# A change to a kernel

A Trainium2 kernel in Tile. Each change is traced through the code before it is run; then its result is given, and at the end why.

## The inputs

From the reference program:

~~~python
D_MODEL = 1024
BATCH = 1
SEQ = 256
DEPTH = 2
D_BRANCH = 512
M_HEADS = 4
M_HEAD_DIM = D_BRANCH // M_HEADS
M_CHUNK = 64
M_CONV = 4
R_BLOCKS = 8
R_BLOCK_DIM = D_BRANCH // R_BLOCKS
R_CONV = 4
R_C = 8.0
A_HEADS = 8
A_HEAD_DIM = D_BRANCH // A_HEADS
IDX_HEADS = 8
IDX_DIM = 64
TOPK_MAX = 256
Q_BLOCK = 128
ROPE_THETA = 10000.0
D_FF = 3 * D_MODEL
FFN_CONV = 3
EPS = 1e-6
IN_SPLITS = (
    2 * D_BRANCH,
    D_BRANCH,
    D_BRANCH,
    M_HEADS,
    M_HEADS,
    D_BRANCH,
    D_BRANCH,
    D_BRANCH,
    D_BRANCH,
    D_BRANCH,
    IDX_HEADS * IDX_DIM,
    IDX_DIM,
    IDX_HEADS,
    3 * D_MODEL,
)
N_IN = sum(IN_SPLITS)
DEPTH_2 = 1
D_MIX = 2 * D_MODEL
D_SSD = D_MIX // 2
D_SC = D_MIX - D_SSD
SSD_HEADDIM = 64
SSD_HEADS = D_SSD // SSD_HEADDIM
SSD_GROUPS = 4
SSD_HPG = SSD_HEADS // SSD_GROUPS
SSD_STATE = 128
SSD_CONV = 4
D_XBC = D_SSD + 2 * SSD_GROUPS * SSD_STATE
CHUNK = 128
SC_GROUPS = 16
SC_CONV = 3
N_META = 16
META_PAD = CHUNK - N_META
def setup_inputs(seed=0):
    out = dict(first_inputs(seed))
    for name, value in second_inputs(seed + 1).items():
        if name != "x":
            out[name + "_2"] = value
    return out
def setup_inputs(seed=0):
    import zlib
    import numpy as np
    out = dict(_drawn_inputs(seed))
    spreads = {}
    factors = {'mlstm_i_bias': 64.0,
     'rglru_b_a': 7.557,
     'rglru_b_x': 3.866,
     'ssd_norm_2': 10.044,
     'sc_norm_2': 11.072,
     'router_group_b_2': 24.818,
     'router_expert_b_2': 39.574,
     'norm_final_2': 8.067,
     'mlstm_conv_b': 2.917,
     'mlstm_norm': 2.784,
     'ssd_conv_b_2': 3.128,
     'norm_ffn_2': 7.451}
    for name, (base, spread) in spreads.items():
        noise = np.random.default_rng([zlib.crc32(name.encode()), seed]).standard_normal(out[name].shape)
        drawn = base * np.exp(spread * noise) if base else spread * noise
        out[name] = __import__('jax').numpy.asarray(drawn.astype(out[name].dtype))
    for name, factor in factors.items():
        out[name] = (out[name] * factor).astype(out[name].dtype)
    return out
~~~

## The kernel

This version passes the check below. Parts that the changes do not touch are left out, as marked.

~~~python
from contextlib import ExitStack
import concourse.bass as bass
import concourse.tile as tile
from concourse import mybir
from concourse._compat import with_exitstack
F32 = mybir.dt.float32
F32R = mybir.dt.float32r
I32 = mybir.dt.int32
BF16 = mybir.dt.bfloat16
AF = mybir.ActivationFunctionType
ALU = mybir.AluOpType
AX = mybir.AxisListType
PSUM = bass.MemoryType.PSUM
T = 256
NM = 16
TT2 = T + NM
D = 1024
KD = 8
EPS = 1e-6
BIG = 1e30
AHEAD = 1000
URGENT = 3000
FIRST = 1000000
ROOT_AT = 1
def dram(ap, offset, dims):
    return bass.AP(tensor=ap.tensor, offset=ap.offset + offset, ap=dims)
@with_exitstack
def tile_two_blocks(ctx: ExitStack, tc: tile.TileContext, I, out, dbg=None):
    nc = tc.nc
    V, S, G, PE = nc.vector, nc.scalar, nc.gpsimd, nc.tensor
    dbg = dbg or {}
    cp = ctx.enter_context(tc.tile_pool(name="cp", bufs=1))
    pp = ctx.enter_context(tc.tile_pool(name="pp", bufs=4, space=PSUM))
    pb = ctx.enter_context(tc.tile_pool(name="pb", bufs=4, space=PSUM))
    sp = ctx.enter_context(tc.tile_pool(name="sp", bufs=2))
    rings = {"raw": [], "whi": [], "wlo": []}
    def open_ring(stack, name, raw, split):
        pool = stack.enter_context(tc.tile_pool(name=name, bufs=1, reuse_waits="tile"))
        for tag, n in (("raw", raw), ("whi", split), ("wlo", split)):
            rings[tag] += [(pool, name + tag, n)] * n
    def ring_tile(tag, cols_, dt):
        pool, name, n = rings[tag].pop(0)
        rings[tag].append((pool, name, n))
        return pool.tile([128, cols_], dt, name=name, bufs=n)
    def close_ring(name):
        for tag in rings:
            rings[tag] = [r for r in rings[tag] if r[1] != name + tag]
    def raw_tile():
        return ring_tile("raw", 2048, F32)
    def split_tiles():
        return ring_tile("whi", 1024, F32R), ring_tile("wlo", 1024, F32R)
    def bank():
        return pp.tile([128, 512], F32, name="mm")
    def cbank():
        return pb.tile([128, 512], F32, name="big")
    def long_sum():
        return [cbank().rearrange("p (m t) -> p m t", m=2) for _ in range(4)]
    def dump(name, ap):
        if name in dbg:
            nc.sync.dma_start(dbg[name], ap)
    X = cp.tile([128, KD, TT2], F32, name="X")
    open_ring(ctx, "ra", 3, 4)
    c0 = ExitStack()
    hp_ = c0.enter_context(tc.tile_pool(name="hp", bufs=1))
    hh = hp_.tile([128, KD, TT2], F32R, name="hh")
    hl = hp_.tile([128, KD, TT2], F32R, name="hl")
    rw = c0.enter_context(tc.tile_pool(name="rw", bufs=4, reuse_waits="tile"))
    def raw4(dt=F32):
        return rw.tile([128, 4 * TT2], dt, name="rw")
    c1 = ExitStack()
    c1p = c1.enter_context(tc.tile_pool(name="c1p", bufs=1))
    ld_stack = ExitStack()
    ld = ld_stack.enter_context(tc.tile_pool(name="ld", bufs=2))
    with tc.tile_pool(name="ini", bufs=1) as ini:
        ji = ini.tile([128, 256], I32, name="ji")
        ident = cp.tile([128, 128], F32, name="ident")
# ... lines 77 to 79 left out
        quarter = cp.tile([128, 128], F32, name="quarter")
        V.memset(quarter, 0.25 / D)
        warm = cp.tile([128, 1], F32, name="warm")
        eps_c = cp.tile([128, 3], F32, name="eps_c")
# ... lines 84 to 86 left out
        rs = cp.tile([128, TT2], F32, name="rs")
        V.memset(rs[:, 0:NM], 1.0)
        ge = ini.tile([128, 256], F32, name="ge")
        V.tensor_scalar(ge, ji, 0.0, None, op0=ALU.is_ge)
        mask_t = c1p.tile([128, 256], F32, name="mask_t")
        V.tensor_scalar(mask_t, ge, 0.5, 2 * BIG, op0=ALU.subtract, op1=ALU.mult)
        vis = []
        for qt in range(2):
            le = ini.tile([128, 256], F32, name=f"le{qt}")
            V.tensor_scalar(le, ji, 128.0 * qt, None, op0=ALU.is_le)
            vq = c1p.tile([128, 128 * (qt + 1)], F32, name=f"vis{qt}")
            V.tensor_scalar(vq, le[:, :128 * (qt + 1)], 1.0, BIG, op0=ALU.subtract, op1=ALU.mult)
            vis.append(vq)
        zero = cp.tile([128, TT2], F32, name="zero")
        V.memset(zero, 0.0)
        kT = c1p.tile([128, 4, T], F32, name="kT")
        kiT = c1p.tile([128, T], F32, name="kiT")
        vext = c1p.tile([128, 2, 4, 130], F32, name="vext")
        V.memset(vext[:, :, :, 128:130], 1.0)
    def mm3(o, wh, wl, xh, xl, start, stop, skip=False):
        PE.matmul(o, lhsT=wh, rhs=xh, start=start, stop=False, skip_group_check=skip)
        PE.matmul(o, lhsT=wh, rhs=xl, start=False, stop=False, skip_group_check=skip)
        PE.matmul(o, lhsT=wl, rhs=xh, start=False, stop=stop, skip_group_check=skip)
    def split(hi, lo, src):
        S.activation(hi, src, AF.Copy)
        V.tensor_tensor(lo, src, hi.bitcast(F32), op=ALU.subtract)
    def wload(src, a, b):
        raw = raw_tile()
        v = raw[:, :a * b].rearrange("p (a b) -> p a b", a=a)
        with tc.high_priority(offset=AHEAD):
            nc.sync.dma_start(v, src)
        return v
    def wsplit(v, a, b):
        hi, lo = split_tiles()
        h = hi[:, :a * b].rearrange("p (a b) -> p a b", a=a)
        l = lo[:, :a * b].rearrange("p (a b) -> p a b", a=a)
        with tc.high_priority(offset=AHEAD):
            split(h, l, v)
        return h, l
    def cols(w, c0, n, r0=0, k=KD):
        return w[r0:r0 + 128 * k, c0:c0 + n].rearrange("(k p) c -> p k c", p=128)
    def normed(k, n0, n1):
        return hh[:, k, n0:n1], hl[:, k, n0:n1]
    def proj(w, c0, consume, n0=NM, n1=TT2, per_k=None, x=normed, bank=bank):
        raw = wload(cols(w, c0, 256), KD, 256)
        wide = n1 - n0 > T
        if wide:
            outs = [bank()[:, :n1 - n0] for _ in range(2)]
        else:
            ps = bank().rearrange("p (m t) -> p m t", m=2)[:, :, :n1 - n0]
            outs = [ps[:, 0], ps[:, 1]]
        ws = {}
        def step(m, k):
            if m not in ws:
                ws[m] = wsplit(raw[:, :, 128 * m:128 * m + 128], KD, 128)
            mm3(outs[m], ws[m][0][:, k], ws[m][1][:, k], *x(k, n0, n1),
                k == 0 and (m == 0 or wide), k == KD - 1, skip=True)
        if per_k:
            for k in range(KD):
                for m in range(2):
                    step(m, k)
                per_k(k)
            for m in range(2 if wide else 0):
                consume(m, outs[m])
        else:
            for m in range(2):
                for k in range(KD):
                    step(m, k)
                if wide:
                    consume(m, outs[m])
        if not wide:
            consume(ps)
    def plain(k):
        pass
    def load_few(parts, n):
        raw = raw_tile()[:, :KD * n].rearrange("p (k c) -> p k c", k=KD)
        c = 0
        for w, c0, m in parts:
            nc.sync.dma_start(raw[:, :, c:c + m], cols(w, c0, m))
            c += m
        hi, lo = (t.rearrange("p (k r c) -> p k r c", k=KD, c=n) for t in split_tiles())
        split(hi, lo, raw[:, :, None, :].to_broadcast([128, KD, 128 // n, n]))
        return (hi.rearrange("p k r c -> p k (r c)"), lo.rearrange("p k r c -> p k (r c)"))
    def proj_few(parts, n, n0, n1, x=normed):
        wh, wl = load_few(parts, n)
        ps = bank()[:, :n1 - n0]
        for k in range(KD):
            mm3(ps, wh[:, k], wl[:, k], *x(k, n0, n1), k == 0, k == KD - 1)
        return ps
    def proj_tok(w, c0, consume):
        ps = [bank(), bank()]
        for c in range(2):
            raw = wload(cols(w, c0, 512, 512 * c, 4), 4, 512)
            for j in range(2):
                wh, wl = wsplit(raw[:, 2 * j:2 * j + 2], 2, 512)
                for tt in range(2):
                    for i in range(2):
                        k = 4 * c + 2 * j + i
                        ts = slice(NM + 128 * tt, NM + 128 * tt + 128)
                        PE.matmul(ps[tt], lhsT=hh[:, k, ts], rhs=wh[:, i], start=k == 0, stop=False)
                        PE.matmul(ps[tt], lhsT=hh[:, k, ts], rhs=wl[:, i], start=False, stop=False)
                        PE.matmul(ps[tt], lhsT=hl[:, k, ts], rhs=wh[:, i], start=False, stop=k == KD - 1)
        for tt in range(2):
            consume(tt, ps[tt])
    def down_step(acc, w2, first, last, rh, rl, done=None):
        raw = wload(w2, 2, 1024)
        ws = [wsplit(raw[:, i:i + 1], 1, 1024) for i in range(2)]
        pairs = [(0, 1), (2, 3), (4, 5), (6, 7)] if last else [range(KD)]
        for p, pair in enumerate(pairs):
            for i in range(2):
                for m in pair:
                    ms = slice(128 * m, 128 * m + 128)
                    mm3(acc[m // 2][:, m % 2], ws[i][0][:, 0, ms], ws[i][1][:, 0, ms], rh[:, i], rl[:, i],
                        first and i == 0 and m % 2 == 0, last and i == 1, skip=True)
            if last:
                if p:
# ... lines 203 to 208 left out
    def flush(keep=0):
        while len(later) > keep:
            f, *a = later.pop(0)
            f(*a)
    def defer(*call):
        flush()
        later.append(call)
    def defer_more(*call):
        later.append(call)
    chains = []
    def tick(n=2):
        for c in chains[:n]:
            if next(c, "end") == "end":
                chains.remove(c)
    def finish(c):
        while c in chains:
            if next(c, "end") == "end":
                chains.remove(c)
    def warm_root(f=AF.Ln):
        tc.keep_in_program_order(S.activation(warm, eps_c[:, 2:3], f))
    def square_sum(ps, lo=NM, hi=TT2, g=None, start=True):
        n = hi - lo
        sums = []
        @urgent
        def step(k):
            if k % 2 == 0:
                sums.append(sp.tile([128, 2, T], F32, name="sq", bufs=2)[:, :, :n])
            if g is not None:
                S.activation(sums[-1][:, k % 2], X[:, k, lo:hi], AF.Square, scale=g[:, k:k + 1])
            elif k % 2:
                S.activation(sums[-1], X[:, k - 1:k + 1, lo:hi], AF.Square)
            if k % 2 and k > 1:
                V.tensor_tensor(sums[0], sums[0], sums.pop(), op=ALU.add)
        def total():
            for i in range(2):
                PE.matmul(ps, lhsT=quarter, rhs=sums[0][:, i], start=start and i == 0, stop=i == 1,
                          skip_group_check=True)
        return step, total
    def at_step(n, f):
        return lambda k: f() if k == n else None
    def inv_root_cols(o, v, add=EPS / 4):
        q, z = (sp.tile([128, 2], F32, name=nm)[:, :v.shape[1]] for nm in ("cq", "cz"))
        S.activation(q, v, AF.Sqrt, bias=eps_c[:, 0:1])
        V.reciprocal(o, q)
        V.scalar_tensor_tensor(z, v, add, o, op0=ALU.add, op1=ALU.mult)
        V.tensor_tensor(z, z, q, op=ALU.add)
        V.reciprocal(o, z)
    def urgent(f):
        def g(*a, **k):
            with tc.high_priority(offset=URGENT):
                return f(*a, **k)
        return g
    def inv_root(o, v, add=EPS / 4, bias=0):
        n = v.shape[1]
        q = sp.tile([128, T], F32, name="rq", bufs=1)[:v.shape[0], :n]
        S.activation(q, v, AF.Ln, bias=eps_c[:v.shape[0], bias:bias + 1])
        S.activation(q, q, AF.Exp, scale=-0.5)
        V.scalar_tensor_tensor(o, v, add, q, op0=ALU.add, op1=ALU.mult)
        V.tensor_tensor(o, o, q, op=ALU.mult)
        V.tensor_scalar(o, o, -0.25, 0.75, op0=ALU.mult, op1=ALU.add)
        V.tensor_tensor(o, o, q, op=ALU.mult)
    def scale_split(g, lo=NM, hi=TT2, ks=range(KD)):
        for k in ks:
            hn = sp.tile([128, T], F32, name="hn", bufs=4)[:, :hi - lo]
            V.scalar_tensor_tensor(hn, X[:, k, lo:hi], g[:, k:k + 1], rs[:, lo:hi], op0=ALU.mult, op1=ALU.mult)
            split(hh[:, k, lo:hi], hl[:, k, lo:hi], hn)
    def scaling(g, k0, n=4):
        def step(k):
            if (k + 1) % (KD // n) == 0:
                scale_split(g, ks=[k0 + k // (KD // n)])
        return step
    class RawSplit:
        def __init__(self, g, before=0):
            self.g, self.lo = g, NM - before
            self.h, self.l = ([raw4(F32R)[:, :4 * (T + before)].rearrange("p (k t) -> p k t", k=4)
                               for _ in range(2)] for _ in range(2))
            if before:
                for q in range(2):
                    for dst, src in ((self.h, hh), (self.l, hl)):
                        S.activation(dst[q][:, :, :before], src[:, 4 * q:4 * q + 4, self.lo:NM].bitcast(F32), AF.Copy)
        def of(self, k, n0=NM, n1=TT2):
            return tuple(r[k // 4][:, k % 4, n0 - self.lo:n1 - self.lo] for r in (self.h, self.l))
        def __call__(self, p):
            with tc.high_priority(offset=URGENT):
                for k in (2 * p, 2 * p + 1):
                    h, l = self.of(k)
                    g = self.g[:, k:k + 1]
                    S.activation(h, X[:, k, NM:], AF.Copy, scale=g)
                    ins = V.scalar_tensor_tensor(l, X[:, k, NM:], g, h.bitcast(F32), op0=ALU.mult, op1=ALU.subtract)
            return ins
    def conv(o, ps, w, b, taps, n):
        if b is None:
            S.activation(o, ps, AF.Copy, scale=w(taps - 1))
        else:
            S.activation(o, ps, AF.Identity, bias=b, scale=w(taps - 1))
        for j in range(1, taps):
            V.scalar_tensor_tensor(o[:, j:n], ps[:, :n - j], w(taps - 1 - j), o[:, j:n],
                                   op0=ALU.mult, op1=ALU.add)
    def log1p_small(o, e, tmp):
        s, s2 = tmp
        V.tensor_scalar(s, e, 2.0, None, op0=ALU.add)
        V.reciprocal(s, s)
        V.tensor_tensor(s, s, e, op=ALU.mult)
        V.tensor_tensor(s2, s, s, op=ALU.mult)
        V.tensor_scalar(o, s2, 1.0 / 17, 1.0 / 15, op0=ALU.mult, op1=ALU.add)
        for d in (13, 11, 9, 7, 5, 3, 1):
            V.tensor_tensor(o, o, s2, op=ALU.mult)
            V.tensor_scalar(o, o, 1.0 / d, None, op0=ALU.add)
        V.scalar_tensor_tensor(o, o, 2.0, s, op0=ALU.mult, op1=ALU.mult)
    def softplus(o, x, tmp):
        e, s, s2 = tmp
        V.tensor_scalar(e, x, -1.0, None, op0=ALU.mult)
        V.tensor_tensor(e, e, x, op=ALU.min)
        S.activation(e, e, AF.Exp)
        log1p_small(o, e, (s, s2))
        V.scalar_tensor_tensor(o, x, 0.0, o, op0=ALU.max, op1=ALU.add)
    def load_params(name, parts, eng=None):
        n = sum(r for r, _ in parts)
        rows = sp.tile([128, 128], F32, name="prow")
# ... lines 328 to 331 left out
        ps = bank()[:, :n]
        PE.transpose(ps, rows[:n], ident[:n, :n])
        pc = cp.tile([128, n], F32, name=name)
        V.tensor_copy(pc, ps)
        res, r0 = [], 0
        for r, _ in parts:
# ... lines 338 to 340 left out
    def vec(ap):
        return ap.rearrange("(m p) -> m p", p=128)
    def mat(ap):
        return ap.rearrange("j (m p) -> (j m) p", p=128)
    with ld_stack:
        xtok = [ld.tile([128, D], F32, name="xtok") for _ in range(2)]
# ... lines 347 to 351 left out
        copies, raws = [], {}
# ... lines 353 to 366 left out
        with first:
            meta = ld.tile([16, D], F32, name="meta")
# ... lines 369 to 373 left out
            pos_i = ld.tile([128, T], I32, name="pos_i")
            with tc.high_priority(offset=FIRST):
                S.dma_start(pos_i, dram(I["positions"], 0, [[0, 128], [1, T]]))
            inv = ld.tile([128, 1], F32, name="inv")
            with tc.high_priority(offset=FIRST):
                S.dma_start(inv, I["inv_freq"])
            ang = ld.tile([128, T], F32, name="ang")
# ... lines 381 to 383 left out
            MAGIC = 12582912.0
            nrd = ld.tile([128, T], F32, name="nrd")
# ... lines 386 to 390 left out
            cos = c1p.tile([128, T], F32, name="cos")
            sin = c1p.tile([128, T], F32, name="sin")
# ... lines 393 to 400 left out
    def params1(l):
        Q = P1[l] = {}
# ... lines 403 to 411 left out
        ifb = Q["ifb"] = cp.tile([128, 8], F32, name=f"ifb{l}")
        G.dma_start(ifb[:, 0:4], dram(I["mlstm_i_bias"][l], 0, [[0, 128], [1, 4]]))
        G.dma_start(ifb[:, 4:8], dram(I["mlstm_f_bias"][l], 0, [[0, 128], [1, 4]]))
        for t_, nm in (("wa", "rglru_w_a"), ("wx", "rglru_w_x")):
            w_ = Q[t_] = b1.tile([128, 4, 128], F32, name=t_)
# ... lines 417 to 420 left out
        sm = b1.tile([128, 3, 4], F32, name="sm")
        splus = b1.tile([128, 4], F32, name="splus")
        nlam = b1.tile([128, 4], F32, name="nlam")
        V.tensor_scalar(nlam, Q["lam"], -1.0, None, op0=ALU.mult)
        softplus(splus, nlam, (sm[:, 0], sm[:, 1], sm[:, 2]))
        for nm, f in (("sc_n", -4.0), ("sc_p", 4.0)):
            Q[nm] = b1.tile([128, 4], F32, name=nm)
            V.tensor_scalar(Q[nm], splus, f, None, op0=ALU.mult)
    def block1(l):
        W = I["w_in"][l]
        g_mix = P1[l]["g_mix"] if l else g0
        cs_r = b1.tile([128, 2, T], F32, name="f2", bufs=6)
        def rope_into(dst, ps, c, s):
            n = ps.shape[1]
            sw = b1.tile([128, 2, T], F32, name="f2", bufs=6)[:, :n]
            for b in range(4):
                a = 32 * (b ^ 1)
                S.activation(sw[32 * b:32 * b + 32], ps[a:a + 32], AF.Copy)
            t1 = b1.tile([128, 2, T], F32, name="f2", bufs=6)[:, :n]
            V.tensor_tensor(t1, ps, c[:, None, :].to_broadcast([128, n, T]), op=ALU.mult)
            V.tensor_tensor(sw, sw, s[:, None, :].to_broadcast([128, n, T]), op=ALU.mult)
            V.tensor_tensor(dst, t1, sw, op=ALU.add)
# ... lines 443 to 449 left out
        def q_root():
            total()
            urgent(inv_root)(rs[:, NM:], st)
            V.tensor_tensor(cs_r[:, 0], cos, rs[:, NM:], op=ALU.mult)
            V.tensor_tensor(cs_r[:, 1], sin, rs[:, NM:], op=ALU.mult)
        def rope_raw(dst):
            return lambda ps: rope_into(dst, ps, cs_r[:, 0], cs_r[:, 1])
        def q1_done(ps):
            rope_raw(qi[:, 0:2])(held[0])
            rope_raw(qi[:, 2:4])(ps)
# ... lines 460 to 464 left out
        proj(W, 4872, q1_done, per_k=at_step(ROOT_AT, q_root), x=raw)
        ps = proj_few([(W, 5128, 64)], 64, NM, TT2, raw)
        rope_raw(kiT[:, None, :])(ps[:, None, :])
        ps = proj_few([(W, 5192, 8), (W, 2048, 8)], 16, NM, TT2, raw)
        msb = b1.tile([16, T], F32, name="f1", bufs=4)
# ... lines 470 to 473 left out
        Q = P1[l]
# ... lines 475 to 478 left out
        def index_chain():
            for qt in range(2):
                n = 128 * (qt + 1)
                acc = b1.tile([128, n], F32, name=f"acc{qt}")
                for hp in (0, 2):
                    for j in range(2):
# ... lines 485 to 489 left out
                        rl = b1.tile([128, 2, T], F32, name="f2", bufs=6)[:, :, :n]
# ... lines 491 to 498 left out
                m8 = b1.tile([128, 8], F32, name="m8", bufs=2)
# ... lines 500 to 504 left out
                bq = b1.tile([128, n], F32, name=f"bias{qt}")
# ... lines 506 to 510 left out
        def attention_chain():
            for qt, h0, nh in ((0, 0, 8), (1, 0, 4), (1, 4, 4)):
# ... lines 513 to 529 left out
                nm = b1.tile([128, 8], F32, name="nm", bufs=2)[:, :nh]
                V.tensor_reduce(nm, s, axis=AX.X, op=ALU.max, negate=True)
                den = b1.tile([128, 8], F32, name="den", bufs=2)[:, :nh]
# ... lines 533 to 541 left out
                for q in range(2):
# ... lines 543 to 545 left out
                    pt = b1.tile([128, 512], F32, name="f2", bufs=6)
# ... lines 547 to 561 left out
        def gate_chain():
            g3 = b1.tile([128, 3, 2, 4], F32, name="g3")
# ... lines 564 to 573 left out
            lfi = b1.tile([4, 2, T], F32, name="f2", bufs=6)
# ... lines 575 to 589 left out
        def rglru_chain():
            for m in range(4):
# ... lines 592 to 595 left out
                tr = b1.tile([128, 2, T], F32, name="f2", bufs=6)
# ... lines 597 to 600 left out
                a2 = b1.tile([128, T], F32, name="f1", bufs=4)
# ... lines 602 to 613 left out
        def mlstm_chain():
            c_s = 0.25 * 128 ** -0.5
            mst = b1.tile([128, 2, 4, 4], F32, name="mst")
            num = f4([128, 2, 4, 128])
            for hp in range(2):
                Ps = []
                for j in range(2):
# ... lines 621 to 623 left out
                    e = b1.tile([128, 384], F32, name="f15", bufs=4)
# ... lines 625 to 635 left out
                for tt in range(2):
# ... lines 637 to 648 left out
                    for j in range(2):
                        h = 2 * hp + j
                        sqm = b1.tile([128, 128], F32, name="sqm", bufs=2)
# ... lines 652 to 671 left out
            for hp in range(2):
# ... lines 673 to 676 left out
                ya = b1.tile([128, 2, T], F32, name="f2", bufs=6)
# ... lines 678 to 681 left out
        w8 = b1.tile([128, 2, 8], F32, name="w8")
        gi = b1.tile([128, 2, 4], F32, name="gi")
        gf = b1.tile([128, 2, 4], F32, name="gf")
        lf = b1.tile([128, 2, 4], F32, name="lf")
        rows = b1.tile([4, 3, T], F32, name="rows")
        bm = b1.tile([128, 2, 8], F32, name="bm")
        em = b1.tile([128, 2, 4], F32, name="em")
        def few_chain():
            ps = cbank()
            for tt in range(2):
                PE.transpose(ps[:, 16 * tt:16 * tt + 16], msb[:, 128 * tt:128 * tt + 128], ident[:16, :16])
            mt = ps[:, :32].rearrange("p (a b) -> p a b", a=2)
            V.tensor_scalar(w8, mt[:, :, 0:8], 8.0 ** -0.5, None, op0=ALU.mult)
            V.tensor_tensor(gi, mt[:, :, 8:12], ifb[:, None, 0:4].to_broadcast([128, 2, 4]), op=ALU.add)
            V.tensor_tensor(gf, mt[:, :, 12:16], ifb[:, None, 4:8].to_broadcast([128, 2, 4]), op=ALU.add)
            yield
            chains.append(gate_chain())
            yield from index_chain()
# ... lines 700 to 713 left out
        yBh, yBl = (fp.tile([128, 4, T], F32R, name=nm, bufs=2) for nm in ("yh", "yl"))
        yCh, yCl = (fp.tile([128, 4, T], F32R, name=nm, bufs=2) for nm in ("yh", "yl"))
        def rx_done(c, ps):
            for j in range(2):
                m = 2 * c + j
                conv(xr[:, m], ps[:, j], lambda tap: rcw[:, 4 * tap + m:4 * tap + m + 1], rcb[:, m:m + 1], 4, T)
# ... lines 720 to 729 left out
        def mqk_done(c, ps):
            for j in range(2):
                m = 2 * c + j
                y = b1.tile([128, T], F32, name="f1", bufs=4)
                conv(y, ps[:, j], lambda tap: mcw[:, 8 * tap + m:8 * tap + m + 1], mcb[:, m:m + 1], 4, T)
                th = b1.tile([128, T], F32, name="f1", bufs=4)
                S.activation(th, y, AF.Tanh, scale=0.5)
                dst = (mq if m < 4 else mk)[:, m % 4]
                V.scalar_tensor_tensor(dst, th, 1.0, y, op0=ALU.add, op1=ALU.mult)
# ... lines 739 to 745 left out
        def mo_done(c, ps):
            o = og[:, 2 * c:2 * c + 2]
            S.activation(o, ps, AF.Tanh, scale=0.5)
            for j in range(2):
                V.tensor_scalar(o[:, j], o[:, j], 1.0, mnm[:, 2 * c + j:2 * c + j + 1], op0=ALU.add, op1=ALU.mult)
# ... lines 751 to 758 left out
        for n, i in enumerate((1, 2, 0)):
# ... lines 760 to 764 left out
            if n == 1:
                yAh, yAl = (fp.tile([128, 4, T], F32R, name=nm, bufs=2) for nm in ("yh", "yl"))
            yh, yl = ((yAh, yAl), (yBh, yBl), (yCh, yCl))[i]
            for mp in range(4):
                mg = mgs[mp // 2][:, 2 * (mp % 2):2 * (mp % 2) + 2]
                th = b1.tile([128, 2, T], F32, name="f2", bufs=6)
# ... lines 771 to 785 left out
                if n == 2:
                    mh = b1.tile([128, 2, T], F32R, name="mh", bufs=2)
                    ml = b1.tile([128, 2, T], F32R, name="ml", bufs=2)
# ... lines 789 to 801 left out
        step, total = square_sum(st)
        def u_root():
            total()
            urgent(inv_root)(rs[:, NM:], st)
        def with_root(ps):
            h = b1.tile([128, 2, T], F32, name="f2", bufs=6)
            V.tensor_tensor(h, ps, rs[:, None, NM:].to_broadcast([128, 2, T]), op=ALU.mult)
            return h
        def g_done(f, pr, ps):
            for j in range(2):
                m = 2 * f + j
                conv(pr[:, j], ps[:, j], lambda tap: fcw[:, 24 * tap + m:24 * tap + m + 1], fcb[:, m:m + 1], 3, T)
            S.activation(pr, pr, AF.Gelu_apprx_tanh)
        def u_done(f, pr, ps):
            if f != 1:
                flush()
            V.tensor_tensor(pr, pr, ps, op=ALU.mult)
            mh = b1.tile([128, 2, T], F32R, name="mh", bufs=2)
            ml = b1.tile([128, 2, T], F32R, name="ml", bufs=2)
            split(mh, ml, pr)
            if f == 11:
                raws["mix"] = RawSplit(*((P1[1]["g_mix"],) if l == 0 else (g12, 2)))
            (defer if f != 1 else defer_more)(down_step, acc, cols(I["ffn_down"][l], 0, D, 256 * f, 2), f == 0, f == 11, mh, ml, raws["mix"])
        raw = raws["ffn"].of
        proj(Wu, 0, held.append, per_k=step, x=raw)
        proj(Wu, 3072, held.append, per_k=at_step(ROOT_AT, u_root), x=raw)
        for f in range(1, 12):
            pr = b1.tile([128, 2, T], F32, name="f2", bufs=6)
            def g1_done(ps):
                pr0 = b1.tile([128, 2, T], F32, name="f2", bufs=6)
                g_done(0, pr0, with_root(held[0]))
                u_done(0, pr0, with_root(held[1]))
                g_done(1, pr, with_root(ps))
            if f == 1:
                proj(Wu, 256, g1_done, per_k=scaling(g_ffn, 0), x=raw)
            else:
                proj(Wu, 256 * f, lambda ps: g_done(f, pr, ps))
                if f == 2:
                    flush(1)
            if f == 1:
                proj(Wu, 3072 + 256, lambda ps: u_done(f, pr, with_root(ps)), per_k=scaling(g_ffn, 4), x=raw)
            else:
                proj(Wu, 3072 + 256 * f, lambda ps: u_done(f, pr, ps))
            if l == 0 and f == 5:
                params1(1)
            if l == 1 and f == 5:
                late_params()
        flush()
        dump(f"x{l}", X)
    P2 = {}
    def late_params():
        j3 = b1.tile([128, 128], I32, name="f1", bufs=4)
# ... lines 854 to 856 left out
        j4 = b1.tile([128, 128], I32, name="f1", bufs=4)
# ... lines 858 to 864 left out
        P2["b"] = load_params("p2b", [(8, vec(I["norm_final"])), (8, vec(I["norm_ffn_2"][0]))])
        for i, nm in enumerate(("dt_bias_2", "A_log_2")):
            G.dma_start(prow2[:, i], dram(I[nm][0], 0, [[0, 128], [1, 16]]))
        for b in range(2):
# ... lines 869 to 875 left out
        V.tensor_tensor(g_f1e, g_f1, g_f1, op=ALU.mult)
        V.tensor_scalar(g_f1e, g_f1e, EPS, None, op0=ALU.add)
        ge = sp.tile([128, 2, 8], F32, name="ge")
# ... lines 879 to 882 left out
        V.tensor_scalar(g_f1e, g_f1e, 0.5, None, op0=ALU.mult)
        V.tensor_tensor(g12, P2["a"][0], P2["b"][0], op=ALU.mult)
        warm_root()
        ps = bank()[:, :NM]
        step, total = square_sum(ps, 0, NM)
        for k in range(KD):
            step(k)
        total()
        inv_root(rs[:, :NM], ps)
        scale_split(P2["a"][0], 0, NM)
        V.memset(rs[:, :NM], 1.0)
    prow2 = cp.tile([128, 2, 16], F32, name="prow2")
    Dcol = cp.tile([128, 8], F32, name="Dcol")
    g12 = cp.tile([128, 8], F32, name="g12")
    g_f1e = cp.tile([128, 8], F32, name="g_f1e")
    rbias = cp.tile([128, 20], F32, name="rbias")
    wr = cp.tile([128, KD, 20], F32, name="wr")
    before = cp.tile([128, 2, 128], BF16, name="before")
    slot = cp.tile([128, 128], F32, name="slot")
    down4 = cp.tile([128, 4], F32, name="down4")
    with c1:
        b1 = c1.enter_context(tc.tile_pool(name="b1", bufs=1, reuse_waits="tile"))
        fp = c1.enter_context(tc.tile_pool(name="fp", bufs=5, reuse_waits="tile"))
        def f5():
            return fp.tile([128, 4 * T], F32, name="f4")
        def r4_():
            return raw4()[:, :4 * T]
        fours = []
        def f4(shape):
            f = fours.pop(0)
            fours.append(f)
            return f().rearrange("p (a b c) -> p a b c", a=shape[1], b=shape[2]) if len(shape) == 4 else \
                f()[:, :shape[1] * shape[2]].rearrange("p (a b) -> p a b", a=shape[1])
        for l in range(2):
            block1(l)
            if "stop" in dbg and dbg["stop"] == l:
                return
    c3 = ctx.enter_context(ExitStack())
    c2 = ExitStack()
    open_ring(c3, "rb", 2, 0)
    b2 = c2.enter_context(tc.tile_pool(name="b2", bufs=1, reuse_waits="tile"))
    W = I["w_in_2"][0]
    g_mix, scv, sbv, ssn, xcw, scn = P2["a"]
    g_f1, g_ffn = P2["b"]
    def roots():
        total()
        urgent(inv_root)(rs[:, NM:], st, EPS * EPS / 4, 1)
        tc.keep_in_program_order(S.activation(na, prow2[:, 1], AF.Exp))
    def residual():
        with tc.issue_after(z_ins[-1].ins):
            inv_root(r1, s1)
        for k in range(KD):
            V.scalar_tensor_tensor(X[:, k, NM:], X[:, k, NM:], g_f1[:, k:k + 1], r1, op0=ALU.mult, op1=ALU.mult)
        dump("xb1", X)
    warm_root()
    st = cbank()[:, :T]
    step, total = square_sum(st, g=g_f1e)
    r1 = b2.tile([128, T], F32, name="r1")
    na = b2.tile([128, 16], F32, name="na")
    s1 = b2.tile([128, T], F32, name="s1")
    Y = b2.tile([128, 16, T], F32, name="Y")
    dtp = b2.tile([128, 3, 16], F32, name="dtp")
    Ar = b2.tile([16, TT2], F32, name="Ar")
    Ak = b2.tile([128, 3, 16], F32, name="Ak")
    xdt = b2.tile([128, 3, D], F32, name="xdt")
    CB = b2.tile([128, 4, 416], F32, name="CB")
    tl = ((0, 128), (128, 256), (256, 272))
    def dt_chain(dts):
        ps = cbank()
        dt = b2.tile([128, 3, 16], F32, name="dt")
# ... lines 953 to 958 left out
        d3 = b2.tile([128, 3, 3, 16], F32, name="d3")
        softplus(dtp, dt, (d3[:, 0], d3[:, 1], d3[:, 2]))
        dA = b2.tile([128, 3, 16], F32, name="dA")
# ... lines 962 to 964 left out
        ps = cbank()[0:16, :TT2]
# ... lines 966 to 969 left out
        ps = cbank()
# ... lines 971 to 975 left out
    def cb_chain():
        yield
        for g in range(4):
            ps = cbank()
            PE.matmul(ps[:, 0:256], lhsT=B2[:, g, 0:128], rhs=C2_[:, g, 16:272], start=True, stop=True)
            PE.matmul(ps[:, 256:400], lhsT=B2[:, g, 128:256], rhs=C2_[:, g, 128:272], start=True, stop=True)
            PE.matmul(ps[0:16, 400:416], lhsT=B2[:, g, 256:272], rhs=C2_[:, g, 256:272], start=True, stop=True)
            S.activation(CB[:, g, 0:400], ps[:, 0:400], AF.Copy, scale=0.25)
            S.activation(CB[0:16, g, 400:416], ps[0:16, 400:416], AF.Copy, scale=0.25)
            if g % 2:
                yield
    def xdt_chain():
        for q in range(2):
            for i, (a, b) in enumerate(tl):
                ps = cbank()[:b - a]
                for m in range(4):
                    PE.transpose(ps[:, 128 * m:128 * m + 128], xs2[q][:, m, a:b], ident)
                V.tensor_tensor(xdt[:b - a, i, 512 * q:512 * q + 512].rearrange("p (h d) -> p h d", d=64),
                                ps.rearrange("p (h d) -> p h d", d=64),
                                dtp[:b - a, i, 8 * q:8 * q + 8][:, :, None].to_broadcast([b - a, 8, 64]), op=ALU.mult)
            yield
    def ssd_decay(m):
        es = []
        for h in (2 * m, 2 * m + 1):
            ab = cbank()[:, :T]
            PE.matmul(ab, lhsT=ident[0:16, h:h + 1].to_broadcast([16, 128]), rhs=Ar[:, NM:], start=True, stop=True)
            e = b2.tile([128, 416], F32, name="se", bufs=4)
# ... lines 1003 to 1011 left out
            V.tensor_tensor(e[0:16, 400:416], e[0:16, 400:416], CB[0:16, h // 4, 400:416], op=ALU.mult)
            es.append(e)
        return es
    def ssd_chain():
        es = ssd_decay(0)
        yield
        for m in range(8):
            nxt = ssd_decay(m + 1) if m < 7 else None
            po = cbank()[:, :T]
            for i, (a, b) in enumerate(tl):
                c0, q0 = (0, 256, 400)[i], (0, 112, 240)[i]
                for j in range(2):
                    h = 2 * m + j
                    PE.matmul(po[64 * j:64 * j + 64, q0:T], lhsT=xdt[:b - a, i, 64 * h:64 * h + 64],
                              rhs=es[j][:b - a, c0:c0 + T - q0], start=i == 0, stop=i == 2, skip_group_check=True)
            V.scalar_tensor_tensor(Y[:, m], xs2[m // 4][:, m % 4, NM:], Dcol[:, m:m + 1], po, op0=ALU.mult, op1=ALU.add)
            es = nxt
            yield
    def xbc_done(m, ps):
        y = b2.tile([128, TT2], F32, name="cy", bufs=3)
        conv(y, ps, lambda tap: scv[:, 16 * tap + m:16 * tap + m + 1], sbv[:, m:m + 1], 4, TT2)
        th = b2.tile([128, TT2], F32, name="cth", bufs=2)
        S.activation(th, y, AF.Tanh, scale=0.5)
        dst = xs2[m // 4][:, m % 4] if m < 8 else (B2[:, m - 8] if m < 12 else C2_[:, m - 12])
        V.scalar_tensor_tensor(dst, th, 1.0, y, op0=ALU.add, op1=ALU.mult)
    def xbc(c):
        proj(W, 1024 + 256 * c, lambda m, ps: xbc_done(2 * c + m, ps), 0, TT2, plain if c == 4 else None)
    held = []
    def sc_units(c):
        x = normed if c else raws["mix"].of
        gcs = [b2.tile([128, 258], F32, name="gc", bufs=3) for _ in range(2)]
        def c_done(m, ps):
            if c == 0:
                held.append(ps)
            else:
                S.activation(gcs[m], ps, AF.Copy)
        proj(W, 4112 + 256 * c, c_done, 14, TT2, step if c == 0 else None, x)
        yield
        def h_done(m, ps):
            if c == 0 and len(held) < 4:
                held.append(ps)
                return
            gc = gcs[m]
            mm_ = 2 * c + m
            if c == 0:
                V.tensor_tensor(gc, held[m], rs[:, 14:], op=ALU.mult)
                V.tensor_tensor(gc, gc, rs[:, 14:], op=ALU.mult)
            V.tensor_tensor(gc, gc, ps, op=ALU.mult)
            y = Y[:, 8 + mm_]
            S.activation(y, gc[:, 2:258], AF.Copy, scale=xcw[:, 16 + mm_:17 + mm_])
            for j in (1, 2):
                V.scalar_tensor_tensor(y, gc[:, 2 - j:258 - j], xcw[:, 8 * (2 - j) + mm_:8 * (2 - j) + mm_ + 1], y,
                                       op0=ALU.mult, op1=ALU.add)
        proj(W, 5136 + 256 * c, h_done, 14, TT2, at_step(ROOT_AT, roots) if c == 0 else None, x)
        yield
        def b_done(ps):
            o = Y[:, 8 + 2 * c:10 + 2 * c]
            if c == 0:
                urgent(scale_split)(g12)
                for m in range(2):
                    h_done(m, held[2 + m])
                V.tensor_tensor(o, o, rs[:, None, NM:].to_broadcast([128, 2, T]), op=ALU.mult)
            V.tensor_tensor(o, o, ps, op=ALU.mult)
        if c == 0:
            proj(W, 3088, b_done, per_k=plain, x=x, bank=cbank)
        else:
            proj(W, 3088 + 256 * c, b_done)
        yield
    for _ in sc_units(0):
        pass
    ps = cbank()[:, :T]
    step, total = square_sum(ps)
    for k in range(KD):
        step(k)
    total()
    S.activation(s1, ps, AF.Copy)
    B2, C2_, *xs2 = (raw4().rearrange("p (k t) -> p k t", k=4) for _ in range(4))
    zw = b2.tile([128, 2, 64], F32, name="zw")
# ... lines 1090 to 1093 left out
    m_a = b2.tile([128, 416], F32, name="m_a")
    ji2 = b2.tile([128, 416], I32, name="ji2")
# ... lines 1096 to 1098 left out
    tc.keep_in_program_order(V.tensor_scalar(m_a, ji2, 0.0, None, op0=ALU.is_ge))
    V.tensor_scalar(m_a, m_a, 0.5, 2 * BIG, op0=ALU.subtract, op1=ALU.mult)
    for c in (4, 5, 6):
        xbc(c)
    ps = proj_few([(W, 3072, 16)], 16, 0, TT2)
    dts = b2.tile([16, TT2], F32, name="dts")
    S.activation(dts, ps[0:16], AF.Copy)
    xbc(7)
    dtc = dt_chain(dts)
    chains.append(dtc)
    chains.append(cb_chain())
    for c in range(4):
        tick()
        xbc(c)
    xdc = xdt_chain()
    chains.append(xdc)
    ssc = None
    n = 0
    for c in (1, 2, 3):
        for _ in sc_units(c):
            tick()
            if n == 1:
                finish(xdc)
                finish(dtc)
                ssc = ssd_chain()
                chains.append(ssc)
            n += 1
    epsg = b2.tile([32, 2], F32, name="epsg")
    V.memset(epsg[:, 0:1], EPS)
    V.memset(epsg[:, 1:2], 16 * EPS)
    def group_stat(ms, rg, ssd):
        st = bank()[0:32, :T]
        for i, m in enumerate(ms):
            sq = sp.tile([128, 2, T], F32, name="sq", bufs=2)[:, 0]
            S.activation(sq, Y[:, m], AF.Square)
            c = m // 2 if ssd else 2 * (m - 8)
            PE.matmul(st, lhsT=zw[:, 1 - ssd, 32 - c:64 - c], rhs=sq, start=i == 0, stop=i == len(ms) - 1)
        S.activation(rg, st, AF.Sqrt, bias=epsg[:, ssd:ssd + 1])
        V.reciprocal(rg, rg)
    def norm_out(p, n, rg):
        yh = b2.tile([128, 2, T], F32R, name="mh", bufs=2)
        yl = b2.tile([128, 2, T], F32R, name="ml", bufs=2)
        for j in range(2):
            m = 2 * p + j
            rb = bank()[:, :T]
            if m < 8:
                PE.matmul(rb, lhsT=ident[0:32, m // 2:m // 2 + 1].to_broadcast([32, 128]), rhs=rg,
# ... lines 1146 to 1156 left out
    def z_done(c, ps):
        o = b2.tile([128, 2, T], F32, name="zs", bufs=2)
        z_ins.append(S.activation(o, ps, AF.Tanh, scale=0.5))
        V.scalar_tensor_tensor(o, o, 1.0, ps, op0=ALU.add, op1=ALU.mult)
        y = Y[:, 2 * c:2 * c + 2]
        V.tensor_tensor(y, y, o, op=ALU.mult)
    rgs = [b2.tile([32, T], F32, name=f"rg{i}") for i in range(2)]
    for c in range(4):
        if c == 2:
            finish(ssc)
        proj(W, 256 * c, lambda ps: z_done(c, ps))
        tick()
        if c == 2:
            residual()
# ... lines 1171 to 1173 left out
    def router_sums(p):
        if not router:
            ps = bank()
            router["st"], router["pr"] = ps[:, 0:2], ps[:, 32:72].rearrange("p (a c) -> p a c", a=2)
        for k in (2 * p, 2 * p + 1):
            sq = sp.tile([128, 2, T], F32, name="sq", bufs=2)[:, 0]
# ... lines 1180 to 1203 left out
    b3 = c3.enter_context(tc.tile_pool(name="b3", bufs=1, reuse_waits="tile"))
    xtok = b3.tile([128, 2, D], F32, name="xtok3")
    utok = b3.tile([128, 2, D], F32, name="utok")
    g_fin = b3.tile([128, D], F32, name="g_fin")
    G.dma_start(g_fin, dram(I["norm_final_2"], 0, [[0, 128], [1, D]]))
    def tokens(dst, src, q):
        for tt in range(2):
            ps = bank()
            for i in range(4):
                PE.transpose(ps[:, 128 * i:128 * i + 128], src(4 * q + i)[:, 128 * tt:128 * tt + 128], ident)
            S.activation(dst[:, tt, 512 * q:512 * q + 512], ps, AF.Copy)
    for q in range(2):
        xg = b3.tile([128, 4, T], F32, name=("yh", "yl")[q])
# ... lines 1217 to 1220 left out
    rc = b3.tile([128, 2], F32, name="rc")
    inv_root_cols(rc, router["st"])
    lg = b3.tile([128, 2, 20], F32, name="lg")
    for tt in range(2):
        V.scalar_tensor_tensor(lg[:, tt], router["pr"][:, tt], rc[:, tt:tt + 1], rbias, op0=ALU.mult, op1=ALU.add)
    r1 = b3.tile([128, 8, 2], F32, name="r1")
    r4 = b3.tile([128, 8, 2, 4], F32, name="r4")
    def b4(x):
        return x[:, :, None].to_broadcast([128, 2, 4])
    def first_max(oh, v, mx):
        V.tensor_tensor(r4[:, 7], v, b4(mx), op=ALU.is_equal)
        V.tensor_tensor(r4[:, 7], r4[:, 7], down4[:, None, :].to_broadcast([128, 2, 4]), op=ALU.mult)
        V.tensor_reduce(r1[:, 7], r4[:, 7], axis=AX.X, op=ALU.max)
        for o in oh:
            V.tensor_tensor(o, r4[:, 7], b4(r1[:, 7]), op=ALU.is_equal)
    gl = lg[:, :, 0:4]
    goh = b3.tile([128, 2, 4], F32, name="goh")
    goh16 = b3.tile([128, 2, 4], BF16, name="goh16")
    gohr = b3.tile([128, 2, 4], F32, name="gohr")
    V.tensor_reduce(r1[:, 0], gl, axis=AX.X, op=ALU.max)
    first_max((goh16, goh), gl, r1[:, 0])
    ps = cbank()
# ... lines 1243 to 1245 left out
    rank = b3.tile([128, 2, 2], F32, name="rank")
    V.tensor_tensor(gohr, goh, b4(rc), op=ALU.mult)
# ... lines 1248 to 1250 left out
        ps = bank()
# ... lines 1252 to 1282 left out
    cw = b3.tile([128, 2, 4], F32, name="cw")
    most = b3.tile([1, 1], F32, name="most")
    mosti = b3.tile([1, 1], I32, name="mosti")
    big = [[cbank() for _ in range(2)] for _ in range(2)]
    def mm3_tok(o, xh, xl, wh, wl, start, stop):
        PE.matmul(o, lhsT=xh, rhs=wh, start=start, stop=False)
        PE.matmul(o, lhsT=xl, rhs=wh, start=False, stop=False)
        PE.matmul(o, lhsT=xh, rhs=wl, start=False, stop=stop)
    def group_in(p, g):
        sel = []
        for tt in range(2):
            s = b3.tile([128, 128], F32, name="sel", bufs=4)
            V.tensor_scalar(s, slot, rank[:, p, tt:tt + 1], gohr[:, tt, g:g + 1], op0=ALU.is_equal, op1=ALU.mult)
            sel.append(s)
        xh = b3.tile([128, KD, 128], F32R, name="xh", bufs=2)
        xl = b3.tile([128, KD, 128], F32R, name="xl", bufs=2)
# ... lines 1299 to 1307 left out
    def group_weights(p, g, sel):
        selt = b3.tile([128, T], F32R, name="selt", bufs=2)
        cs = b3.tile([128, 4], F32, name="cs", bufs=2)
        pt = bank()
        sel1 = []
        for tt in range(2):
            s = b3.tile([128, 128], F32, name="sel1", bufs=2)
# ... lines 1315 to 1322 left out
    def expert_down(acc, e, hth, htl):
        for c in range(2):
            raw = wload(cols(I["expert_w_down_2"][0, e], 0, D, 256 * c, 2), 2, 1024)
            for i in range(2):
                k = 2 * c + i
                wh, wl = wsplit(raw[:, i:i + 1], 1, 1024)
                for q in range(2):
                    cs = slice(512 * q, 512 * q + 512)
                    mm3_tok(acc[q], hth[:, k], htl[:, k], wh[:, 0, cs], wl[:, 0, cs],
                            e % 4 == 0 and k == 0, e % 4 == 3 and k == 3)
    def group_out(acc, selt):
        yh = b3.tile([128, D], F32R, name="yh")
        yl = b3.tile([128, D], F32R, name="yl")
# ... lines 1336 to 1346 left out
    after = []
    def moe_pass(p):
# ... lines 1349 to 1353 left out
        for g in range(4):
# ... lines 1355 to 1358 left out
            for j in range(4):
# ... lines 1360 to 1377 left out
                a = b3.tile([128, 512], F32, name="a", bufs=2)
# ... lines 1379 to 1383 left out
                hth = b3.tile([128, 4, 128], F32R, name="hth", bufs=2)
                htl = b3.tile([128, 4, 128], F32R, name="htl", bufs=2)
# ... lines 1386 to 1396 left out
    fs = b3.tile([128, 2, 3], F32, name="fs")
    rf = b3.tile([128, 2], F32, name="rf")
    def last_norm():
        warm_root(AF.Sqrt)
        y = [b3.tile([128, D], F32, name=nm) for nm in ("yh", "yl")]
        for q in range(2):
            cs = slice(512 * q, 512 * q + 512)
            for tt in range(2):
                sq = b3.tile([128, 512], F32, name="a", bufs=2)
# ... lines 1406 to 1423 left out
_INS = ['x', 'positions', 'norm_mix', 'w_in', 'mlstm_conv_w', 'mlstm_conv_b', 'mlstm_i_bias', 'mlstm_f_bias',
# ... lines 1425 to 1430 left out
_OUTS = [((1, 256, 1024), 'float32')]
def inv_freq():
    import numpy as _np
    f = (10000.0 ** (-_np.arange(0, 64, 2, dtype=_np.float64) / 64)).astype(_np.float32)
    return _np.ascontiguousarray(_np.tile(f, 4)[:, None])
def kernel(**inputs):
# ... lines 1437 to 1443 left out
    for name in _INS + ["inv_freq"]:
        a = inv_freq() if name == "inv_freq" else _np.ascontiguousarray(inputs[name])
        arrays[f"in_{name}_dram"] = a
        args[name] = nc.dram_tensor(f"in_{name}_dram", a.shape, _mybir.dt.from_np(a.dtype), kind="ExternalInput").ap()
    outs = []
    for i, (shape, dtype) in enumerate(_OUTS):
        dt = _mybir.dt.from_np(_np.dtype(dtype))
        outs.append(nc.dram_tensor(f"out_{i}_dram", shape, dt, kind="ExternalOutput").ap())
# ... lines 1452 to 1456 left out
~~~

## The check

Each version is built for the chip and then run in the instruction-level simulator with its race detector on. The run must end, and the outputs must be finite and agree with the reference within bounds. A version can fail by a data race, a semaphore race, a deadlock, NaN or inf, wrong values, a read of memory that it has not written, or a refusal by the build. The simulator fills memory that was never written with NaN and refuses most reads of bytes that still belong to an earlier tile. Tile gives a tile its slot at its first write; tiles of one tag take their slots in the order in which the code first writes them, while other ready work may be reordered; a deadlock over slots is found when the kernel is built. The race detector takes semaphore waits and drains, with what follows from them, as order. Queue order serves between TensorE's matmuls and transposes, except in the row-tile case below; on another engine it does not order a compute instruction's write after an earlier compute instruction's read, whatever the distance. It also counts as data races, when nothing orders them, two engines on one PSUM bank and 32-partition quadrant, reads included; two matmuls from different row tiles of one tiling mode into one bank and quadrant; and two Pool instructions in which different Q7 cores both read or both write the same 16 partitions, the cores being counted from each operand's start partition. A wait on an engine's compute instruction covers its earlier compute instructions. Most reads of SBUF or PSUM bytes last written under another tensor's name are refused, padding included.

## Change 1, to the kernel above

~~~diff
--- before.py
+++ after.py
@@ -226,10 +226,9 @@
                 chains.remove(c)
     def warm_root(f=AF.Ln):
         tc.keep_in_program_order(S.activation(warm, eps_c[:, 2:3], f))
-    def square_sum(ps, lo=NM, hi=TT2, g=None, start=True):
+    def square_sum(ps, lo=NM, hi=TT2, g=None, fast=True):
         n = hi - lo
         sums = []
-        @urgent
         def step(k):
             if k % 2 == 0:
                 sums.append(sp.tile([128, 2, T], F32, name="sq", bufs=2)[:, :, :n])
@@ -241,9 +240,8 @@
                 V.tensor_tensor(sums[0], sums[0], sums.pop(), op=ALU.add)
         def total():
             for i in range(2):
-                PE.matmul(ps, lhsT=quarter, rhs=sums[0][:, i], start=start and i == 0, stop=i == 1,
-                          skip_group_check=True)
-        return step, total
+                PE.matmul(ps, lhsT=quarter, rhs=sums[0][:, i], start=i == 0, stop=i == 1)
+        return (urgent(step) if fast else step), total
     def at_step(n, f):
         return lambda k: f() if k == n else None
     def inv_root_cols(o, v, add=EPS / 4):
@@ -884,7 +882,7 @@
         V.tensor_tensor(g12, P2["a"][0], P2["b"][0], op=ALU.mult)
         warm_root()
         ps = bank()[:, :NM]
-        step, total = square_sum(ps, 0, NM)
+        step, total = square_sum(ps, 0, NM, fast=False)
         for k in range(KD):
             step(k)
         total()
@@ -1043,9 +1041,13 @@
         def c_done(m, ps):
             if c == 0:
                 held.append(ps)
+            elif c == 1:
+                V.tensor_tensor(gcs[m], ps, rs[:, 14:], op=ALU.mult)
             else:
                 S.activation(gcs[m], ps, AF.Copy)
-        proj(W, 4112 + 256 * c, c_done, 14, TT2, step if c == 0 else None, x)
+        proj(W, 4112 + 256 * c, c_done, 14, TT2, (step, scaling(g12, 4), None, None)[c],
+             raws["mix"].of if c < 2 else normed, cbank if c == 1 else bank)
+        yield
         yield
         def h_done(m, ps):
             if c == 0 and len(held) < 4:
@@ -1067,24 +1069,18 @@
         def b_done(ps):
             o = Y[:, 8 + 2 * c:10 + 2 * c]
             if c == 0:
-                urgent(scale_split)(g12)
                 for m in range(2):
                     h_done(m, held[2 + m])
                 V.tensor_tensor(o, o, rs[:, None, NM:].to_broadcast([128, 2, T]), op=ALU.mult)
             V.tensor_tensor(o, o, ps, op=ALU.mult)
         if c == 0:
-            proj(W, 3088, b_done, per_k=plain, x=x, bank=cbank)
+            proj(W, 3088, b_done, per_k=scaling(g12, 0), x=x, bank=cbank)
         else:
             proj(W, 3088 + 256 * c, b_done)
         yield
-    for _ in sc_units(0):
-        pass
-    ps = cbank()[:, :T]
-    step, total = square_sum(ps)
-    for k in range(KD):
-        step(k)
-    total()
-    S.activation(s1, ps, AF.Copy)
+    sc0, sc1 = sc_units(0), sc_units(1)
+    for u in (sc0, sc0, sc0, sc1):
+        next(u)
     B2, C2_, *xs2 = (raw4().rearrange("p (k t) -> p k t", k=4) for _ in range(4))
     zw = b2.tile([128, 2, 64], F32, name="zw")
     tc.keep_in_program_order(V.memset(zw, 0.0))
@@ -1098,8 +1094,15 @@
     G.iota(ji2[:, 400:416], pattern=[[1, 16]], base=0, channel_multiplier=-1)
     tc.keep_in_program_order(V.tensor_scalar(m_a, ji2, 0.0, None, op0=ALU.is_ge))
     V.tensor_scalar(m_a, m_a, 0.5, 2 * BIG, op0=ALU.subtract, op1=ALU.mult)
-    for c in (4, 5, 6):
+    for c in (4, 5):
         xbc(c)
+    ps = cbank()[:, :T]
+    step, total = square_sum(ps, fast=False)
+    for k in range(KD):
+        step(k)
+    total()
+    S.activation(s1, ps, AF.Copy)
+    xbc(6)
     ps = proj_few([(W, 3072, 16)], 16, 0, TT2)
     dts = b2.tile([16, TT2], F32, name="dts")
     S.activation(dts, ps[0:16], AF.Copy)
@@ -1112,17 +1115,13 @@
         xbc(c)
     xdc = xdt_chain()
     chains.append(xdc)
-    ssc = None
-    n = 0
-    for c in (1, 2, 3):
-        for _ in sc_units(c):
-            tick()
-            if n == 1:
-                finish(xdc)
-                finish(dtc)
-                ssc = ssd_chain()
-                chains.append(ssc)
-            n += 1
+    for n, _ in enumerate(u for c in (1, 2, 3) for u in (sc1 if c == 1 else sc_units(c))):
+        tick()
+        if n == 1:
+            finish(xdc)
+            finish(dtc)
+            ssc = ssd_chain()
+            chains.append(ssc)
     epsg = b2.tile([32, 2], F32, name="epsg")
     V.memset(epsg[:, 0:1], EPS)
     V.memset(epsg[:, 1:2], 16 * EPS)
~~~

### Trace

1. The hunks, in order.
 - `square_sum`: `start` becomes `fast`, the urgency is now optional, and `skip_group_check=True` goes from the two `quarter` matmuls. It touches tag "sq" (2 slots) and the caller's PSUM `ps`.
 - `late_params`: passes `fast=False`; priority only.
 - `sc_units`, C part: for c == 1 `c_done` multiplies `ps` by `rs[:, 14:]`. The projection gets a per-c `per_k`, raw operands for c < 2, and `cbank` for c == 1. One `yield` is added above the existing one.
 - `b_done`: `urgent(scale_split)(g12)` goes. The c == 0 B projection gets `per_k=scaling(g12, 0)`.
 - Driver: the full drain of `sc_units(0)` becomes `for u in (sc0, sc0, sc0, sc1): next(u)`.
 - The `s1` square sum moves from before the `B2` tiles to between `xbc(5)` and `xbc(6)`.
 - The loop over c in 1, 2, 3 becomes an `enumerate` that goes on with `sc1`.

2. `square_sum`. `step` fills sq slots: k=0 allocates A, k=1 writes A, k=2 allocates B, k=3 writes B and adds it into A, then the third tile takes B's slot, and so on to k=7. Two live tiles, two slots. `total` issues i=0 with start and i=1 with stop into one output, which is an ordinary accumulation group. In the tail, `st = cbank()[:, :T]` and the `s1` sum own whole banks. Some block 1 call sites are left out, so whether one shares a bank with an open group is not shown. The printed ones, `square_sum(st)`, `square_sum(ps, 0, NM, fast=False)`, `square_sum(st, g=g_f1e)` and `square_sum(ps, fast=False)`, pass no `start`. Nothing fails on the printed lines.

3. New `c_done` for c == 1. `V.tensor_tensor(gcs[m], ps, rs[:, 14:], op=ALU.mult)`: `ps` has n1 - n0 = 272 - 14 = 258 columns, `gcs[m]` is [128, 258], and `rs[:, 14:]` has 258. One input is in PSUM and one in SBUF, and the output is in SBUF. This is legal for VectorE; the Trainium skill's PSUM page allows at most one tensor input from PSUM. `rs[:, 14:16]` are 1.0 from `V.memset(rs[:, :NM], 1.0)`, and 16.. come from `roots` inside the c == 0 H projection. Operand closed.

4. Raw operands for c == 1. `RawSplit(g12, 2)` has `lo` = 14, so `of(k, 14, 272)` gives columns 0:258 of its tiles. This fits 4 * (256 + 2) = 1032 of 4 * 272 = 1088. The four "rw" slots are then retaken by `B2, C2_, *xs2`, whose first writes come in `xbc_done`, after the C projection of `sc1` is traced, so the release covers those reads. No stale operand here.

5. PSUM for `sc1`. `wide` is true (258 > 256), so two `cbank`s are taken. `held` collects four "mm" tiles from c == 0 (two C, two H). Giving the C projection of `sc1` the "big" tag means that it takes no "mm" bank. No slot cycle appears at this point.

6. The `per_k` of `scaling`. With n=4, KD // n = 2, so the step runs `scale_split` at k = 1, 3, 5, 7 with ks = [k0 + k // 2]. For k0 = 4 this writes hh and hl blocks 4, 5, 6, 7; for k0 = 0 it writes blocks 0, 1, 2, 3. The second set belongs only to the c == 0 B projection. The question is whether that projection is reached.

7. The generator by hand. `sc_units` now reads: C projection, `yield`, `yield`, H projection, `yield`, B projection, `yield`. The driver calls `next(sc0)` three times.
 - First: runs C with `step`, fills held[0:2], stops at the first yield.
 - Second: resumes, does no work, stops at the added yield.
 - Third: runs H with `roots` at k == 1, fills held[2:4], stops at the yield before `b_done`.
 The fourth item, `next(sc1)`, runs the C projection of c == 1 and stops. `sc0` therefore stands in front of its B projection.

8. Is `sc0` resumed later? The only other driver is `enumerate(u for c in (1, 2, 3) for u in (sc1 if c == 1 else sc_units(c)))`, which names `sc1` and new generators for 2 and 3. `sc0` is a name this diff introduces, so unchanged left-out lines cannot name it. The B part of c == 0 never runs: neither `scaling(g12, 0)`, nor `h_done(m, held[2 + m])`, nor the multiply of `o`.

9. First consequence: hh and hl blocks 0 to 3 keep their earlier contents, written in block 1 with `g_ffn` by `scale_split`. They are the same tiles and finite, so `xbc`, `proj_few` and later projections read old activations for half of k. That alone would give wrong values.

10. Second consequence: Y. Who writes `Y[:, 8]` and `Y[:, 9]`? In `h_done`, `y = Y[:, 8 + mm_]` with mm_ = 2c + m. For c == 0 the H projection takes the branch `held.append(ps)` and returns, since len(held) goes 2, 3, 4. The later calls sat in the skipped `b_done`. For c = 1, 2, 3 the indices are 10..15. `ssd_chain` writes `Y[:, m]` for m 0..7 and `z_done` touches `Y[:, 2 * c:2 * c + 2]` for c 0..3, again 0..7. So 2 * 256 * 4 = 2048 bytes per partition of Y are never written.

11. Who reads them? `group_stat` does `S.activation(sq, Y[:, m], AF.Square)`, and its non-SSD branch uses `c = m // 2 if ssd else 2 * (m - 8)`, meant for m = 8.. on. `norm_out` uses m = 2 * p + j with a separate case beside `if m < 8`. The calls and part of `norm_out` are left out, but sixteen blocks of Y must reach the output product, and these functions exist for the second eight.

12. What do the bytes hold? `b2` is opened after `with c1:` has closed c1p, b1 and fp, so its space was in use by earlier tiles. The 16 KiB Y tile lands in that region, and its unwritten columns hold bytes last written under another name, which the simulator refuses. Where some were never written, they hold the NaN fill. Both come from a read of memory never written as Y.

13. Remaining places. The loop now yields 3 + 4 + 4 = 11 times. n == 0 is the empty yield and n == 1 follows H of c == 1, so `ssc` is bound before `finish(ssc)`. The unused `gc` tiles of `sc0` are never written, so they take no slot and cannot block `sc1`. The moved `s1` sum reads X before `residual` changes it, and `s1` is written before `inv_root(r1, s1)`. No race or cycle appears.

14. Weighing. Two faults follow from the doubled `yield` against three `next(sc0)` calls: stale hh/hl blocks (finite, seen only at comparison) and unwritten `Y[:, 8:10]`. The second is on every schedule and stops the run at the read, before any comparison of outputs. The forecast is a read of unwritten or foreign bytes at the squares of Y.

Verdict before the run: it reads memory that it has not written, or goes out of bounds (chance of passing: 3 in 100).

### Result

The version read memory that it had not written, or went out of bounds.

~~~text
RuntimeError: Attempt to read data for sbuf tensor Y_11775 (id: 1312) accessed memory that's potentially conflicting with
  - f1_7529 (line 599, id: 871)
  - f1_10443 (line 855, id: 1173)
~~~

## Trying a fix

Steps 7, 8 and 10 found it: the added `yield` uses up one of three `next(sc0)` calls, so `Y[:, 8:10]` is never written. The refused read of Y_11775 meets bytes of block 1's f1_7529 and f1_10443, as step 12 expected. Removing that `yield` matches stops to calls.

~~~diff
--- before.py
+++ after.py
@@ -1049,5 +1049,4 @@
              raws["mix"].of if c < 2 else normed, cbank if c == 1 else bank)
         yield
-        yield
         def h_done(m, ps):
             if c == 0 and len(held) < 4:
~~~

Three calls now run C, H and B of `sc0`, so `Y[:, 8:10]` and the hh and hl blocks 0 to 3 are written before `sc1` starts. The last loop stops 2 + 3 + 3 = 8 times, and `ssc` is bound at n == 1, after B of c == 1. The three "gc" slots suffice, since `sc0` finishes with its two first. A slot cycle among the PSUM banks is the remaining, small risk. Chance of passing: 92 in 100.

The patched version passed the check.

The pass confirms that with one stop fewer `sc0` reaches its B projection and Y is fully written; the patched version was not run on a chip. This cures the fault and adds no order. It gives up only the added empty stop, so the last loop calls `tick()` 8 times, not 11. A fourth `sc0` in the driver's tuple would also reach the B projection, but it was not run.

## Why change 1 failed

The rule that decides is the check's: most reads of SBUF or PSUM bytes last written under another tensor's name are refused. In the kernel before the change, `for _ in sc_units(0)` drained the generator whatever its number of stops, so the writes behind the last one could not be lost.

A chip would be harmed too: by the code, stale data would enter the normalisation and the output (not run).

The trace in hindsight. Steps 7, 8 and 10 decided it, and they hold. Step 11 rested partly on left-out callers of `group_stat` and on the left-out part of `norm_out`; the message settles that Y is read while it holds foreign bytes, though not which instruction reads. Step 12's alternative of a NaN fill is settled for the refused read, which met bytes of earlier tiles. Step 2 left unseen callers of `square_sum` open; the patched version keeps that edit and passes. Step 9 is too broad in one detail: in those blocks only the columns from `NM` on are stale, since `scale_split(P2["a"][0], 0, NM)` in `late_params` had already written the first `NM`. The second fault, stale hh and hl blocks 0 to 3 in step 9, has the same root and goes with it, since the third `next(sc0)` now runs the projection with `scaling(g12, 0)`.

To carry over. When a generator that was drained by a loop is stepped by a fixed number of `next` calls, count its yields against those calls and check which writes lie behind the last stop reached.
